# A change to a kernel

A Trainium2 kernel in raw Bass. Each change is traced through the code before it is run; then its result is given, and at the end why.

## The inputs

From the reference program:

~~~python
D_MODEL = 1024
BATCH = 1
SEQ = 512
DEPTH = 2
EPS = 1e-6
NEG_INF = -1e30
FORCED_SCORE = 1e9
NSA_HEADS = 8
NSA_KV_GROUPS = 2
NSA_HEAD_DIM = 64
CMP_BLOCK = 32
CMP_STRIDE = 16
CMP_HIDDEN = 256
SEL_BLOCK = 64
SEL_TOP_N = 16
WINDOW = 512
NSA_Q_BLOCK = 64
MLA_HEADS = 8
MLA_Q_RANK = 256
MLA_KV_RANK = 128
MLA_NOPE_DIM = 64
MLA_ROPE_DIM = 32
MLA_V_DIM = 64
ROPE_THETA = 10000.0
ATTN_Q_BLOCK = 128
REL_BUCKETS = 32
REL_MAX_DIST = 128
CONV_WIDTH = 3
D_FF = 2816
N_EXPERTS = 8
TOP_K = 2
D_FF_EXPERT = 1408
MOE_ROW_BLOCK = 256
NSA_Q_W = NSA_HEADS * NSA_HEAD_DIM
NSA_KV_W = NSA_KV_GROUPS * NSA_HEAD_DIM
NSA_GATE_W = NSA_HEADS * 3
EVEN_IN_SIZES = (NSA_Q_W,) + (NSA_KV_W,) * 6 + (NSA_GATE_W, MLA_Q_RANK, MLA_KV_RANK, MLA_ROPE_DIM)
EVEN_IN_W = sum(EVEN_IN_SIZES)
MIX_OUT_W = NSA_HEADS * NSA_HEAD_DIM + MLA_HEADS * MLA_V_DIM
CHUNK = 64
SSM_WIDTH = D_MODEL // 4
SSM_GROUP = 16
SSM_GROUPS = SSM_WIDTH // SSM_GROUP
SSM_STATE = 64
GMLP_WIDTH = D_MODEL // 4
def setup_inputs(seed=0):
    out = dict(first_inputs(seed))
    for name, value in second_inputs(seed + 1).items():
        if name != "x":
            out[name + "_2"] = value
    return out
def setup_inputs(seed=0):
    import zlib
    import numpy as np
    out = dict(_drawn_inputs(seed))
    spreads = {}
    factors = {'nsa_q_norm': 7.212,
     'nsa_k_norm': 3.805,
     'nsa_cmp_pos': 2.939,
     'mla_cq_norm': 3.705,
     'mla_ckv_norm': 3.895,
     'mla_q_norm': 4.744,
     'mla_k_norm': 5.407,
     'moe_b_router': 3.222,
     'attn_norm_g_2': 3.213,
     'ssm_a_re_2': 64.0,
     'ssm_a_im_2': 38.568,
     'ssm_log_dt_2': 40.048,
     'ssm_b_re_2': 53.88,
     'ssm_b_im_2': 53.64,
     'ssm_c_re_2': 54.096,
     'ssm_c_im_2': 54.704,
     'ssm_b_glu_2': 64.0,
     'gmlp_v_g_2': 8.0,
     'gmlp_b_s_2': 7.371,
     'q_norm_g_2': 8.0,
     'k_norm_g_2': 8.0,
     'lambda_k2_2': 3.829,
     'subln_g_2': 40.933,
     'ffn_norm_g_2': 4.272,
     'conv_b_2': 4.24}
    for name, (base, spread) in spreads.items():
        noise = np.random.default_rng([zlib.crc32(name.encode()), seed]).standard_normal(out[name].shape)
        drawn = base * np.exp(spread * noise) if base else spread * noise
        out[name] = jnp.asarray(drawn.astype(out[name].dtype))
    for name, factor in factors.items():
        out[name] = (out[name] * factor).astype(out[name].dtype)
    return out
~~~

## The kernel

This version passes the check below. Parts that the changes do not touch are left out, as marked.

~~~python
import math
from contextlib import ExitStack
import numpy as np
import concourse.bass as bass
from concourse import mybir
F32 = mybir.dt.float32
F32R = mybir.dt.float32r
I32 = mybir.dt.int32
U32 = mybir.dt.uint32
ALU = mybir.AluOpType
AXIS = mybir.AxisListType
ACT = mybir.ActivationFunctionType
P = 128
T = 512
NT = T // P
D = 1024
KD = D // P
HN, DH = 8, 64
NC = 31
QK = 96
FF = 2816
KF = FF // P
NE, FE = 8, 1408
KE = FE // P
CAP = 160
TAIL = CAP - P
SHARED = 6
VECS = 544
PER_BANK = 512 // CAP
L2 = 2
EPS = 1e-6
BIG = -1e30
BUCKETS, MAX_DIST = 32, 128
REV = T + P
BANKS = 8
HEAD_ROW = 6 * T + 32
S5_TABS = 3 * T
S5_MATS = 3 * P
# ... lines 39 to 45 stand in the diff
UNIT = SLOT // 4
UNITS = 6
ROUND = 12582912.0
TWO_PI_HI = 6.28125
TWO_PI_LO = 2 * math.pi - 6.28125
CONST = {}
_at = 0
for _name, _w in (("ident", P), ("eps", 1), ("one", 1), ("mean64", P), ("mean256", P), ("mean128", P), ("mean96", QK),
                  ("rotm", QK), ("rotd", P), ("bandm", T), ("bandd", T), ("cosm", T), ("sinm", T),
                  ("cosd", T), ("sind", T), ("maskb", 64), ("maskc", 8), ("iota", CAP), ("before", P), ("rows31", 1),
                  ("linit", L2), ("omli", L2)):
    CONST[_name] = (_at, _w)
    _at += _w
CONSTS = _at
EARLY = P + 2
def shape_constants():
    f = np.float32
    c = np.zeros((P, CONSTS), f)
    def put(name, a):
        at, w = CONST[name]
        a = np.asarray(a, f)
        c[:a.shape[0], at:at + w] = a
    put("ident", np.eye(P))
    put("mean64", np.kron(np.eye(2), np.full((64, 64), 1 / 64)))
    put("mean256", np.full((P, P), 1 / 256))
    put("mean128", np.full((P, P), 1 / 128))
    put("mean96", np.full((QK, QK), f(1) / f(96)))
    rotm, rotd = np.zeros((QK, QK)), np.zeros((P, P))
    for m, start, half in ((rotm, 64, 16), (rotd, 0, 32), (rotd, 64, 32)):
        for i in range(half):
            m[start + half + i, start + i] = -1
            m[start + i, start + half + i] = 1
    put("rotm", rotm)
    put("rotd", rotd)
    row, col = np.arange(P)[:, None], np.arange(T)[None, :]
    put("bandm", np.where(row + T - P - col >= 0, 0, -BIG))
# ... lines 82 to 117 left out
def build(nc, A, out, upto=99):
    ctx = ExitStack()
    with ctx:
# ... lines 121 to 147 left out
        small = sb("small", 642)
# ... lines 149 to 159 left out
        def region(base, *dims):
            n = int(np.prod(dims))
            ap = arena[:, base:base + n]
            if len(dims) == 2:
                return ap.rearrange("p (a b) -> p a b", a=dims[0])
            return ap
# ... lines 166 to 180 left out
        SCR = 22784
# ... lines 182 to 192 left out
        xn = region(SCR, 2, D)
        junk = region(SCR + 2 * D, D)
        sq = region(SCR, 3, T)
        rt = region(SCR + 3 * T, 2, T)
        cqT = region(SCR + 5 * T, 2, T)
        ckvT = region(SCR + 7 * T, T)
        s_buf = region(SCR, 3, T)
        p_buf = region(SCR + 3 * T, 3, T)
        pT_buf = region(SCR + 6 * T, 2, T)
        rp = region(18688, 2, T)
        rq = region(18688 + 2 * T, 2, T)
        rp2 = region(SCR + 5 * T, 2, T)
        rq2 = region(18688 + 4096 - 2 * T, 2, T)
        hid = region(0, KF, T)
        sg = region(SCR, 2, T)
        acc = region(SCR, 4, T)
        gg = region(SCR + 4 * T, 2, T)
        cs = region(SCR, 2, T)
        cu = region(SCR + 2 * T, 2, T)
        cacc = region(SCR + 4 * T, 2, T)
        hid_hi = hid_r[:, 0:KE * T].rearrange("p (k t) -> p k t", k=KE)
        hid_lo = hid_r[:, KE * T:2 * KE * T].rearrange("p (k t) -> p k t", k=KE)
        mix_hi, mix_lo = hid_hi, hid_lo
        unit_buf = unit_r[:, :].rearrange("p (u a n) -> p u a n", u=UNITS, a=2)
        unscaled = region(21504, 2, T)
        rows_in = region(0, 4, D)
        rows_out = region(4 * D, 2, D)
        sgE = region(6 * D, 2, CAP)
        zero_rows = region(21504, D)
        got = region(15360, 8, D)
        y_hi, y_lo = (y_r[:, 2 * D * a:2 * D * (a + 1)].rearrange("p (b d) -> p b d", b=2) for a in range(2))
        slotT = slot_r.rearrange("p (b t) -> p b t", b=2)
        xg = region(6 * D + 640, KD, CAP)
        hidE = region(6 * D + 1920, KE, CAP)
        yT = region(6 * D + 3680, KD, CAP)
        xn4 = region(11264, NT, D)
        onehot = {0: region(6 * D + 3680, NT, CAP), NE - 1: region(11264, NT, CAP)}
        uT = region(0, 2, T)
        ugv = region(1024, NT, T)
        qD = region(3072, 4, T)
        kD = region(5120, 4, T)
# ... lines 234 to 240 stand in the diff
        s5_mats = [mats0] + [region(13824 + 2 * S5_MATS * b, 6, P) for b in range(S5_BUFS - 1)]
        z_re, z_im, z_sum = (xnT[:, i, :] for i in range(3))
        turned = [xnT[:, 3 + i, :] for i in range(3)]
        out_parts = [xnT[:, 6, :], xnT[:, 7, :], region(16128, T)]
        s5_wide = region(15360, 2, D)
        s5_turned = region(17408, 8, 3 * P)
        s5_b = region(20480, 2, 256)
        s5_c = region(20992, 2, 256)
        tab_cos, tab_sin = region(15360, 4, T), region(17408, 4, T)
        tab_tmp = region(19456, 2, 4 * 256)
        tab_sum = region(19456, 4, T)
        tab_dif = region(23808, 4, T)
        wn = krT[:, :].rearrange("p (a b) -> p a b", a=4)
        wT = wT_buf[:, :].rearrange("p (a b) -> p a b", a=4)
        vn = region(21760, NT, 256)
        dead = CONST["bandm"][0]
        vgain = cst[:, dead:dead + 256]
        lamrow = cst[:, dead + 256:dead + 512].rearrange("p (a b) -> p a b", a=4)
        dead = CONST["cosm"][0] + 2 * S5_MATS
        subg = cst[:, dead:dead + P]
        lamjunk = cst[:, dead + P:dead + 2 * P]
        sgl = region(11264, 2, T)
        _s = [0]
        def small_cols(n, of=small):
            at = _s[0]
            _s[0] += n
            return small[:, at:at + n]
        ssq = small_cols(4)
        half_ms = small_cols(4)
        lnv = small_cols(4)
        rstd = small_cols(4)
        mx = small_cols(8)
        nmx = small_cols(8)
        psumsum = small_cols(8)
        coef = small_cols(8)
# ... lines 276 to 324 left out
        def wait_filled(eng, key):
            eng.wait_ge(*filled_sem(key))
            return bank(key)
        def drained_sem(key):
            return (over_drained if over(key) else bank_drained)[number[key] % BANKS]
        def wait_drained(eng, key):
            eng.wait_ge(drained_sem(key), number[key] // BANKS + 1)
# ... lines 332 to 395 left out
        def nsa_units(g):
            made_units = []
            for h in range(4 * g, 4 * g + 4):
                for b, kind in enumerate(("cmp", "sel", "win")):
                    made_units.append(dict(
# ... lines 401 to 405 left out
                        v=lambda kt, w, kind=kind: (vc[0:w, :] if kind == "cmp" else
                                                    vsw[0:w, kt, (0 if kind == "sel" else P):][:, 0:P]),
# ... lines 408 to 410 left out
        for h in range(8):
            mla_units.append(dict(
# ... lines 413 to 415 left out
                v=lambda kt, w, h=h: vm[:, kt, P * (h // 2):P * (h // 2) + P],
# ... lines 417 to 452 left out
        def _(pe):
# ... lines 454 to 546 left out
            def order(k0, kn, kh):
                steps_ = [(k, t) for k in range(k0, k0 + kn) for t in range(NT)]
                return steps_ if k0 + kn < kh else sorted(steps_, key=lambda s_: s_[1])
# ... lines 550 to 667 left out
            def attention(stage, first=-3, end=None):
                base, todo = steps[stage]
                for i in range(first, len(todo) if end is None else end):
# ... lines 671 to 680 left out
                    if 0 <= i + 1 < len(todo):
# ... lines 682 to 686 left out
                        for kt in range((n + P - 1) // P):
                            w = min(P, n - kt * P)
                            ins = pe.transpose(ps[0:w, kt * P:kt * P + P], p_buf[:, j % 3, kt * P:kt * P + w],
                                               c("ident"))
                        fill(ins, ("T", j))
                    if i >= 0:
# ... lines 693 to 698 left out
                        for kt in range(kts):
                            w = min(P, n - kt * P)
                            ins = pe.matmul(ps[:, 0:u["vw"]], pT_buf[0:w, j % 2, kt * P:kt * P + P],
                                            u["v"](kt, w), start=kt == 0, stop=kt == kts - 1)
# ... lines 703 to 1018 left out
            for l in range(L2):
# ... lines 1020 to 1035 left out
                                             (KD * P, KD, P, W[:, at + (h + 1) * P:at + (h + 2) * P]))
                    fmajor3((f"g2_{l}", g["name"], "raw", 0), mm2.us[2 * (h % 2):2 * (h % 2) + 2])
                normed(groups2(l), f"g2_{l}", mm2)
                s5_loads.append((len(chunks), l, 1, 8))
                def spatial_gate():
                    wait_drained(pe, ("wt", l))
                    for t in range(NT):
                        ps = claim(("sgu", l, t))
                        pe.wait_ge(S("vn_ready"), NT * l + t + 1)
                        for h in range(4):
                            ins = pe.matmul(ps[:, h * 64:(h + 1) * 64], wT[:, h, :], vn[:, t, h * 64:(h + 1) * 64],
                                            start=True, stop=True)
                        fill(ins, ("sgu", l, t))
                def state_in(i):
                    n = 8 * l + i
                    pe.wait_ge(s5_landed[i % S5_BUFS], 32 * (s5_nth(l, i) + 1))
                    for m in range(3):
                        ps = claim(("bu", l, i, m))
                        fill(pe.matmul(ps[:, :], s5_mats[i % S5_BUFS][:, m, :], uT[:, i // 4, :], start=True, stop=True),
                             ("bu", l, i, m))
                def state_out(i):
                    ps = claim(("yp", l, i))
                    pe.wait_ge(S("out_parts_ready"), 8 * l + i + 1)
                    for m in range(3):
                        ins = pe.matmul(ps[:, :], s5_mats[i % S5_BUFS][:, 5 - m, :], out_parts[m], start=m == 0,
                                        stop=m == 2)
                    fill(ins, ("yp", l, i))
                def score(m):
                    h, t = divmod(m, NT)
                    n = P * (t + 1)
                    for cc in range(2):
                        cp = slice(64 * cc, 64 * cc + 64)
                        ps = claim(("S2", l, m, cc))
                        fill(pe.matmul(ps[:, 0:n], qD[cp, h, t * P:(t + 1) * P], kD[cp, h, 0:n], start=True, stop=True),
                             ("S2", l, m, cc))
                def turn_probs(m):
# ... lines 1072 to 1078 stand in the diff
                    h, t = divmod(m, NT)
                    ps = claim(("O2", l, m))
                    wait_drained(pe, ("T2", l, m))
                    for kt in range(t + 1):
                        ins = pe.matmul(ps[:, 0:P], pT_buf[:, m % 2, kt * P:(kt + 1) * P],
# ... lines 1084 to 1091 stand in the diff
                        values(i - 1)
                def turn_tile(k):
                    if k >= 4:
                        pe.wait_ge(S("subln_done"), 4 * l + k - 3)
                    ps = claim(("mt", l, k))
                    for t in range(NT):
                        src = gate_out[:, k - 2, t * P:(t + 1) * P] if k < 4 else qD[:, k - 4, t * P:(t + 1) * P]
                        ins = pe.transpose(ps[:, t * P:(t + 1) * P], src, c("ident"))
                    fill(ins, ("mt", l, k))
                wait_drained(pe, ("u", l, 1))
                state_in(0)
                pe.wait_ge(S("rope_done"), 16 + 8 * (l + 1))
                wait_drained(pe, ("dn", f"vd{l}", 0, NT - 1))
                for i in range(8):
                    if i < 7:
                        state_in(i + 1)
                    if i == 0:
                        spatial_gate()
                    if i:
                        state_out(i - 1)
                    for m in range(LATE_AT[i], LATE_AT[i + 1]):
                        attend(m)
                        if m == 7:
                            turn_tile(4)
                        if m == 11:
                            turn_tile(5)
                state_out(7)
                attend(12)
                for k in (2, 3):
                    turn_tile(k)
                w = chunk((0, 2, 256, A["ssm_w_glu_2"][l]))
                attend(13)
                pe.wait_ge(S("yg_ready"), 2 * (l + 1))
                for m in range(2):
                    ps = claim(("glu", l, m))
                    for k in range(2):
# ... lines 1128 to 1202 left out
        def _(act):
# ... lines 1204 to 1208 left out
            def drain(ins, key):
                ins.then_inc(drained_sem(key), 1)
# ... lines 1211 to 1219 left out
            def norm_stage(s):
# ... lines 1221 to 1224 left out
                def scaled(t):
                    act.activation(xn_of(s, t), x[:, t, :], ACT.Copy, scale=rstd[:, t:t + 1])\
                       .then_inc(S("xn_scaled"), 1)
                ahead = NT if s == "od_ffn" else 2
                for t in range(NT):
# ... lines 1230 to 1234 left out
                    link(act.activation(lnv[:, t:t + 1], ssq[:, t:t + 1], ACT.Ln, scale=1.0 / D, bias=c("eps")))
                    link(act.activation(rstd[:, t:t + 1], lnv[:, t:t + 1], ACT.Exp, scale=-0.5))
# ... lines 1237 to 1244 left out
            def log_ms(t, bias):
                link(act.activation(lnv[:, t:t + 1], ssq[:, t:t + 1], ACT.Ln, scale=1.0 / D, bias=bias))
            def rstd_and_rows(s, last, bias):
# ... lines 1248 to 1251 left out
                act.activation(rstd, lnv, ACT.Exp, scale=-0.5).then_inc(S("rstd_ready"), 1)
                ps = wait_filled(act, ("rb", s))
                drain(act.activation(rstd_rows(s), ps[:, :], ACT.Copy), ("rb", s))
            def norm_added(s):
# ... lines 1256 to 1259 left out
                link(act.activation(half_ms, ssq, ACT.Identity, scale=1.0 / D, bias=c("eps")))
# ... lines 1261 to 1278 left out
            def round_tile(dst):
                src = whole[:, rounded[0] % 2, :]
                rounded[0] += 1
                act.activation(dst, src, ACT.Copy).then_inc(S("tile_rounded"), 1)
            def round_input(s, t, half):
                name, g0 = norm_gain[s]
                ps = wait_filled(act, ("nt", s, t, half))
                for k in range(4):
                    ins = act.activation(x_hi[:, 4 * half + k, t * P:(t + 1) * P], ps[:, k * P:(k + 1) * P], ACT.Copy,
                                         scale=vcol(name, g0 + 4 * half + k))
# ... lines 1289 to 1291 left out
            def normed(groups, tag, pre):
                ln_exp_table()
                for i in range(len(groups) + 1):
# ... lines 1295 to 1309 left out
                    if i >= 1:
# ... lines 1311 to 1320 left out
                        act.activation(rt[0:r, n % 2, 0:w], rt[0:r, n % 2, 0:w], ACT.Exp, scale=-0.5)\
                           .then_inc(S("rms_ready"), 1)
                        rt_n[0] += 1
            def attention(stage, first=-2, end=None):
                base, todo = steps[stage]
                for i in range(first, len(todo) if end is None else end):
                    if i + 2 < len(todo):
# ... lines 1328 to 1333 left out
                        act.activation(p_buf[:, j % 3, 0:n], s_buf[:, j % 3, 0:n], ACT.Exp, scale=-1.0,
                                       bias=nmx[:, j % 8:j % 8 + 1], accum_out=psumsum[:, j % 8:j % 8 + 1])\
                           .then_inc(S("probs_ready"), 1)
                    if 0 <= i + 1 < len(todo):
# ... lines 1338 to 1345 left out
                        drain(act.activation(pT_buf[0:w, j % 2, 0:kts * P], ps[0:w, 0:kts * P], ACT.Copy), ("T", j))
            def turn_mix(s, tiles, first):
                for t in range(NT):
                    for half in range((tiles + 3) // 4):
# ... lines 1350 to 1352 left out
                        act.activation(mix_hi[:, k0:k0 + n, t * P:(t + 1) * P],
                                       ps[:, 0:n * P].rearrange("p (k q) -> p k q", k=n), ACT.Copy)\
                           .then_inc(S("rows_rounded"), 1)
            norm_stage("ev_mix")
            for h in range(HN):
                for a, w in ((0, 512), (512, REV - 512)):
                    ps = wait_filled(act, ("t5", h, a))
                    drain(act.activation(t5rows[:, h, a:a + w], ps[:, 0:w], ACT.Copy), ("t5", h, a))
# ... lines 1361 to 1363 left out
            def pre1(g):
# ... lines 1365 to 1369 left out
                if g["name"] == "kw":
                    for kv in range(2):
                        for gr in range(2):
# ... lines 1373 to 1375 left out
                            act.activation(z[0:64, :], ps[0:64, :], ACT.Copy)
                            drain(act.activation(z[64:128, 0:T - 1], ps[64:128, 1:T], ACT.Copy), key)
                elif g["name"] == "cq":
                    for t in range(NT):
                        ps = wait_filled(act, ("vs", t))
                        act.activation(vsw[:, t, :], ps[:, 0:256], ACT.Copy)
                        drain(act.activation(gat[:, t * 24:(t + 1) * 24], ps[:, 256:280], ACT.Sigmoid), ("vs", t))
                elif g["name"] == "kc":
                    ps = wait_filled(act, ("kr",))
                    drain(act.activation(krT[64:96, :], ps[64:96, :], ACT.Copy), ("kr",))
# ... lines 1386 to 1390 left out
                elif g["name"] == "mq0":
                    ps = wait_filled(act, ("vcr",))
                    drain(act.activation(vc[0:NC, :], ps[0:NC, 0:P], ACT.Copy), ("vcr",))
            normed(groups1, "g1", pre1)
            for t in range(NT):
                ps = wait_filled(act, ("vm", t))
                drain(act.activation(vm[:, t, :], ps[:, :], ACT.Copy), ("vm", t))
# ... lines 1398 to 1431 left out
            for j in range(KD):
                if j == 1:
                    act.wait_ge(S("log_dt_in"), 16)
                    act.activation(s5("dt")[0:64], log_dt[0:64, 0:L2 * 16:2], ACT.Exp).then_inc(S("s5_dt"), 1)
                    act.activation(s5("dt")[64:P], log_dt[64:P, 1:L2 * 16:2], ACT.Exp).then_inc(S("s5_dt"), 1)
                if j == 4:
                    act.wait_ge(S("s5_args"), 1)
                    act.activation(s5("r"), s5("redt"), ACT.Exp).then_inc(S("s5_exp"), 1)
# ... lines 1440 to 1448 left out
            act.activation(edl, dlt, ACT.Exp).then_inc(S("top2_exp"), 1)
            def gather(e):
                for k0 in range(0, KD, PER_BANK):
                    ps = wait_filled(act, ("xg", e, k0))
                    for k in range(k0, min(KD, k0 + PER_BANK)):
                        ins = act.activation(xg[:, k, :], ps[:, (k - k0) * CAP:(k - k0 + 1) * CAP], ACT.Copy,
                                             scale=vcol("od_ffn_norm", k))
# ... lines 1456 to 1467 left out
            def turn_y(e, half):
                cols = slice(half * 512, (half + 1) * 512)
                if e == NE - 1:
                    for b, w in ((0, P), (1, TAIL)):
# ... lines 1472 to 1474 left out
                        act.activation(y_hi[0:w, b, cols], ps[0:w, :], ACT.Copy).then_inc(S("y_rounded"), 1)
# ... lines 1476 to 1478 left out
                for b, w in ((0, P), (1, TAIL)):
                    key = ("yb", e, half, b)
                    ps = wait_filled(act, key)
                    drain(act.activation(rows_out[0:w, b, cols], ps[0:w, :], ACT.Copy), key)
# ... lines 1483 to 1487 left out
            def turn_s5(q):
                if q:
                    act.wait_ge(S(f"mats_stored{(q - 1) // 2}"), 16 * ((q - 1) % 2 + 1))
                for i in range(4):
                    key = ("s5x", q, i)
                    ps = wait_filled(act, key)
                    drain(act.activation(s5_turned[:, 4 * (i % 2):4 * (i % 2) + 4, (i // 2) * P:(i // 2 + 1) * P],
                                         ps[:, :].rearrange("p (a b) -> p a b", a=4), ACT.Copy,
                                         scale=-1.0 if q % 2 else 1.0), key)
            gather(0)
            for e in range(NE):
# ... lines 1499 to 1501 left out
                for m0 in range(0, KD, PER_BANK):
                    n = min(KD, m0 + PER_BANK) - m0
                    ps = wait_filled(act, ("yt", e, m0))
                    drain(act.activation(yT[:, m0:m0 + n, :], ps[:, 0:n * CAP].rearrange("p (k n) -> p k n", k=n),
                                         ACT.Copy), ("yt", e, m0))
# ... lines 1507 to 1509 left out
                elif e == S5_ROUNDS:
                    for b, w in ((0, P), (1, TAIL)):
                        ps = wait_filled(act, ("oh", b))
                        if b:
                            act.wait_ge(S("tails_clear"), 3)
                        drain(act.activation(slotT[0:w, b, :], ps[0:w, :], ACT.Copy), ("oh", b))
            turn_y(NE - 1, 1)
            n_tokens = act.value_load(most_i[0:1, 0:1], min_val=0, max_val=T)
            with act.If(n_tokens > CAP):
                for t in range(NT):
                    wait_drained(act, ("dn", f"moe{NE - 1}", 1, t))
                pair[0], pair_keys[:] = 0, []
                for e in range(NE):
                    silu_pairs(f"over{e}", KE)
                for t in range(NT):
                    wait_drained(act, ("dn", f"over{NE - 1}", 1, t))
            if upto <= 5:
                return
            act.wait_ge(S(f"tabs_stored{L2 - 1}"), 16 * 6)
            for l in range(L2):
                (norm_added if l else norm_results)(f"at{l}")
                act.wait_ge(S("rstd_ready"), SPLIT_NORMS.index(f"at{l}") + 1)
                for s, dst in ((f"ugv{l}", ugv), (f"vd{l}", vD)):
                    for t in range(NT):
                        key = ("dn", s, 0, t)
                        ps = wait_filled(act, key)
                        drain(act.activation(dst[:, t, :], ps[:, :], ACT.Copy, scale=rstd[:, t:t + 1]), key)
                ln_exp_table()
                wait_drained(act, ("dn", f"ugv{l}", 0, NT - 1))
                for t in range(NT):
                    link(act.activation(s5("junk"), ugv[:, t, 256:512], ACT.Square, accum_out=ssq[:, t:t + 1]))
                link(act.activation(lnv, ssq, ACT.Ln, scale=1.0 / 256, bias=c("eps")))
                act.activation(s5("rstd"), lnv, ACT.Exp, scale=-0.5).then_inc(S("v_rms"), 1)
                ps = wait_filled(act, ("wt", l))
                drain(act.activation(wT, ps[:, :].rearrange("p (a b) -> p a b", a=4), ACT.Copy), ("wt", l))
                act.wait_ge(S("lam_sums"), l + 1)
                act.activation(lam[:, 2:4], lam[:, 0:2], ACT.Exp).then_inc(S("lam_exp"), 1)
                normed(groups2(l), f"g2_{l}", lambda g: None)
                def probs(m):
# ... lines 1549 to 1563 stand in the diff
                    if m >= 2:
                        wait_filled(act, ("O2", l, m - 2))
                    ps = wait_filled(act, ("T2", l, m))
                    drain(act.activation(pT_buf[:, m % 2, 0:n], ps[:, 0:n], ACT.Copy), ("T2", l, m))
                def take_values(m):
                    h, t = divmod(m, NT)
                    at = 2 * (m % 4)
                    ps = wait_filled(act, ("O2", l, m))
                    if m:
                        wait_drained(act, ("O2", l, m - 1))
                    act.activation(qD[:, h, t * P:(t + 1) * P], ps[:, 0:P], ACT.Copy, scale=coef[:, at:at + 1])
                    drain(act.activation(lamjunk, ps[:, 0:P], ACT.Square, scale=coef[:, at:at + 1],
                                         accum_out=sub_s[:, m:m + 1]), ("O2", l, m))
                    if t == NT - 1:
                        wait_drained(act, ("O2", l, m))
                        cols = slice(4 * h, 4 * h + 4)
# ... lines 1580 to 1587 stand in the diff
                        copy_turned(i)
                    if i >= 1:
                        take_values(i - 1)
# ... lines 1591 to 1597 stand in the diff
                    if i == 11:
                        round_late(5)
                for k in (2, 3):
                    round_late(k)
                wait_drained(act, ("yp", l, 7))
                for a in range(2):
                    act.activation(yg[:, a, :], yg[:, a, :], ACT.Gelu_apprx_tanh).then_inc(S("yg_ready"), 1)
                for m in range(2):
                    ps = wait_filled(act, ("glu", l, m))
                    drain(act.activation(sgl[:, m, :], ps[:, :], ACT.Sigmoid, bias=vcol("ssm_b_glu_2", 2 * l + m)),
                          ("glu", l, m))
                ln_exp_table()
                attend(13)
                for m in range(2):
                    act.wait_ge(S("y_gated"), 2 * l + m + 1)
                    act.activation(mix_hi[:, m, :], yg[:, m, :], ACT.Copy).then_inc(S("y_parted"), 1)
                attend(14)
                round_late(6)
                attend(15)
                attend(16)
                round_late(7)
                if upto <= 6 + 2 * l:
                    return
                norm_added(f"ff{l}")
                for half in range(2):
                    a0, a1 = KE * half, KE * (half + 1)
                    for j in range(a0, a1 + 1):
                        if j < a1:
                            n = KF * l + j
                            for a in range(2):
                                wait_drained(act, ("up", f"ffn2_{l}", j, a))
                                if n >= 2:
                                    act.wait_ge(S("gated"), n - 1)
                                f = 22 * a + j
                                act.activation(acc[:, 2 * a + n % 2, :], unscaled[:, a, :], ACT.Identity,
                                               scale=vcol("conv_w_2", 132 * l + 88 + f),
# ... lines 1634 to 1643 left out
        def _(pool):
# ... lines 1645 to 1770 left out
            for q in range(S5_ROUNDS):
# ... lines 1772 to 1791 left out
                else:
                    for m in range(2):
                        for a in range(2):
                            cc = s5_c[:, l, P * m + 64 * a:P * m + 64 * a + 64]
                            ins = pool.tensor_tensor(
                                s5_wide[:, m, a * 512:(a + 1) * 512].rearrange("p (g c) -> p g c", g=8),
                                cc.unsqueeze(1).broadcast_to([P, 8, 64]),
# ... lines 1799 to 1837 left out
                        pool.tensor_tensor(tab_cos[:, :, n:2 * n], tab_cos[:, :, n:2 * n], ta, ALU.subtract)
                        tt(tab_sin[:, :, n:2 * n], tab_sin[:, :, n:2 * n], tb, ALU.add)
                    tt(tab_dif, tab_sin, tab_cos, ALU.subtract)
                    tt(tab_sum, tab_sin, tab_cos, ALU.add)
                    for m, tab in enumerate((tab_cos, tab_dif, tab_sum)):
                        pool.dma_start(s5_dram[l, 4 * half:4 * half + 4, :, m * T:(m + 1) * T]
                                       .rearrange("j p n -> p j n"), tab).then_inc(S(f"tabs_stored{l}"), 16)
            pool.wait_ge(S(f"tabs_stored{L2 - 1}"), 16 * 6)
            pool.memset(got, 0.0).then_inc(S("got_clear"), 1)
            pool.wait_ge(S("got_clear"), 1)
            for half in range(2):
                pool.wait_ge(S(f"rows_out{half}"), 32 * (NE - 1))
            for a in range(2):
                for t in range(NT):
                    i = a * NT + t
                    pool.indirect_dma_start(got[:, i, :], None, results_dram[0:(NE - 1) * CAP, :],
                                            bass.IndirectOffsetOnAxis(row_of[:, i:i + 1], 0),
                                            bounds_check=(NE - 1) * CAP - 1, oob_is_err=False)\
                        .then_inc(S(f"got{i}"), 16)
            if upto <= 5:
                return
            for l in range(L2):
                if l:
                    wait_drained(pool, ("up", f"ffn2_{l - 1}", KF - 1, 1))
                pool.dma_start(wn, A["gmlp_w_s_2"][l].rearrange("h i j -> i h j")).then_inc(S("gmlp_in"), 16)
                pool.dma_start(vgain, A["gmlp_v_g_2"][l:l + 1, :].broadcast_to([P, 256])).then_inc(S("gmlp_in"), 16)
                for i, name in enumerate(("lambda_q1_2", "lambda_k1_2", "lambda_q2_2", "lambda_k2_2")):
                    pool.dma_start(lamrow[:, i, :], A[name][l:l + 1, :].broadcast_to([P, 64])).then_inc(S("gmlp_in"), 16)
                pool.dma_start(subg, A["subln_g_2"][l:l + 1, :].broadcast_to([P, P])).then_inc(S("gmlp_in"), 16)
                pool.wait_ge(S("gmlp_in"), 16 * 7 * (l + 1))
                pool.memset(wn[0:64, :, 64:128], 0.0).then_inc(S("wn_ready"), 1)
                if l == 0:
                    pool.wait_ge(S("results_added"), 2 * NT)
                split(f"in{l}")
                split(f"qk{l}", 6)
                rotary(groups2(l), f"g2_{l}", lambda l=l: split(f"qk{l}", 2))
# ... lines 1874 to 1880 stand in the diff
                    if i >= 0:
                        pool.wait_ge(S("scan_done"), n + 1)
                        if n:
                            pool.wait_ge(S("out_parts_ready"), n)
                        pool.tensor_tensor(z_sum, z_re, z_im, ALU.add).then_inc(S("z_sum_ready"), 1)
                    if i < 7:
                        wait_drained(pool, ("bu", l, i + 1, 0))
                        pool.tensor_tensor(turned[1], turned[0], turned[1], ALU.add).then_inc(S("bu_turned"), 1)
                        pool.tensor_tensor(turned[2], turned[0], turned[2], ALU.subtract).then_inc(S("bu_turned"), 1)
                    if i >= 0:
                        for m in range(max(0, LATE_AT[i] + 1), LATE_AT[i + 1] + 1):
                            merge_maps(m)
                for m in range(LATE_AT[8] + 1, UNITS_LATE):
                    merge_maps(m)
                wait_filled(pool, ("mt", l, 3))
                pool.wait_ge(S("y_split"), 2 * (l + 1))
                split(f"out2_{l}")
                if upto <= 6 + 2 * l:
                    return
                split(f"ff{l}")
                if upto <= 7 + 2 * l:
                    return
        @block.vector
        def _(dve):
            n_link = [0]
            def link(ins):
                n_link[0] += 1
                ins.then_inc(S("dve_chain"), 1)
                dve.wait_ge(S("dve_chain"), n_link[0])
            def drain(ins, key):
                ins.then_inc(drained_sem(key), 1)
            link(dve.memset(relb[32:33, :], 1.0))
            dve.wait_ge(S("rel_in"), 32)
            dve.tensor_copy(relw[0:33, :, :], relb[0:33, :].unsqueeze(2).broadcast_to([33, 8, P]))\
               .then_inc(S("t5_in"), 1)
            for a, n in ((0, 4), (4, 1)):
# ... lines 1917 to 2026 left out
            def attention(stage, first=-3, end=None):
                base, todo = steps[stage]
                for i in range(first, len(todo) if end is None else end):
                    if i + 3 < len(todo):
# ... lines 2031 to 2037 left out
                        drain(dve.tensor_tensor_reduce(out=s_buf[:, j % 3, 0:n], in0=ps[:, 0:n], in1=bias_of(u, t),
                                                       scale=1.0, scalar=3e38, op0=ALU.add, op1=ALU.min,
                                                       accum_out=nmx[:, j % 8:j % 8 + 1]), key)
                    if i >= 0:
                        u, t = todo[i]
                        j = base + i
                        if i % 2 == 0:
                            dve.wait_ge(S("probs_ready"), j + 2)
                            pair_cf, gates = coef[:, j % 8:j % 8 + 2], gates_of(u, t)
# ... lines 2047 to 2049 left out
                        cf = coef[:, j % 8:j % 8 + 1]
# ... lines 2051 to 2310 left out
            for l in range(L2):
# ... lines 2312 to 2318 left out
                for a in range(2):
                    ins = dve.tensor_tensor_reduce(out=lamjunk[:, 64 * a:64 * a + 64], in0=lamrow[:, 2 * a, :], in1=lamrow[:, 2 * a + 1, :],
                                                   scale=1.0, scalar=0.0, op0=ALU.mult, op1=ALU.add,
# ... lines 2322 to 2328 left out
                        dve.wait_ge(S("scan_done"), n)
                    for part, m, tab in ((0, 2, 0), (1, 1, 1), (2, 0, 2)):
                        key = ("bu", l, i, m)
                        ps = wait_filled(dve, key)
                        drain(dve.tensor_tensor(turned[part], ps[:, :], tabs[:, tab, :], ALU.mult), key)
                def scan(i):
                    n = 8 * l + i
                    rb = s5("r")[:, n:n + 1].broadcast_to([P, T])
                    if n:
                        dve.wait_ge(S("out_parts_ready"), n)
                        dve.wait_ge(S("z_sum_ready"), n)
                    dve.wait_ge(S("bu_turned"), 2 * n + 1)
                    dve.tensor_tensor_scan(z_re, rb, turned[1], 0.0, ALU.mult, ALU.add)
                    dve.wait_ge(S("bu_turned"), 2 * n + 2)
                    dve.tensor_tensor_scan(z_im, rb, turned[2], 0.0, ALU.mult, ALU.add).then_inc(S("scan_done"), 1)
                def turn_out(i):
                    n = 8 * l + i
                    tabs = s5_tabs[i % S5_BUFS]
                    dve.wait_ge(S("scan_done"), n + 1)
                    if i:
                        wait_filled(dve, ("yp", l, i - 1))
                    dve.tensor_tensor(out_parts[1], z_re, tabs[:, 1, :], ALU.mult)
                    dve.tensor_tensor(out_parts[2], z_im, tabs[:, 2, :], ALU.mult)
                    dve.wait_ge(S("z_sum_ready"), n + 1)
                    dve.tensor_tensor(out_parts[0], z_sum, tabs[:, 0, :], ALU.mult).then_inc(S("out_parts_ready"), 1)
                turn_in(0)
                dve.wait_ge(S("lam_exp"), l + 1)
                tt(lam[:, 4:5], lam[:, 2:3], lam[:, 3:4], ALU.subtract)
                tt(lam[:, 4:5], lam[:, 4:5], c("linit")[:, l:l + 1], ALU.add)
                link(dve.tensor_scalar(lam[:, 5:6], lam[:, 4:5], -1.0, None, ALU.mult))
                link(dve.tensor_tensor(subg, subg, c("omli")[:, l:l + 1].broadcast_to([P, P]), ALU.mult))
                dve.wait_ge(S("v_rms"), l + 1)
                dve.wait_ge(S("rope_done"), 16 + 8 * (l + 1))
                for t in range(NT):
                    dve.scalar_tensor_tensor(out=vn[:, t, :], in0=ugv[:, t, 256:512], scalar=s5("rstd")[:, t:t + 1],
# ... lines 2364 to 2381 stand in the diff
                       .then_inc(S("ratio_ready"), 1)
                def subln(h):
                    dve.wait_ge(S("sub_rms"), 4 * l + h + 1)
                    for t in range(NT):
                        o = qD[:, h, t * P:(t + 1) * P]
                        ins = dve.scalar_tensor_tensor(out=o, in0=o, scalar=sub_r[:, 4 * h + t:4 * h + t + 1],
                                                       in1=subg, op0=ALU.mult, op1=ALU.mult)
                    ins.then_inc(S("subln_done"), 1)
                def rest_late(k):
                    ps = wait_filled(dve, ("mt", l, k))
                    rows_n[0] += 1
                    dve.wait_ge(S("rows_rounded"), rows_n[0])
# ... lines 2394 to 2401 stand in the diff
                        subln((i - 5) // 4)
                    if i == 7:
                        rest_late(4)
                    if i == 11:
                        rest_late(5)
                for i in range(8):
                    scan(i)
                    if i < 7:
                        turn_in(i + 1)
                    if i == 0:
                        for t in range(NT):
                            ps = wait_filled(dve, ("sgu", l, t))
                            for h in range(4):
                                hs = slice(h * 64, (h + 1) * 64)
                                at = t * P + (h % 2) * 64
                                ins = dve.scalar_tensor_tensor(out=gate_out[:, h // 2, at:at + 64], in0=ps[:, hs],
                                                               scalar=vcol("gmlp_b_s_2", 4 * l + h), in1=ugv[:, t, hs],
                                                               op0=ALU.add, op1=ALU.mult)
                            drain(ins, ("sgu", l, t))
                    a0 = LATE_AT[i]
                    attend(a0)
                    turn_out(i)
                    if i:
                        add_y(l, i - 1)
                    for m in range(a0 + 1, LATE_AT[i + 1]):
                        attend(m)
                add_y(l, 7)
                attend(12)
                for k in (2, 3):
                    rest_late(k)
                attend(13)
                for m in range(2):
                    wait_drained(dve, ("glu", l, 1))
                    dve.tensor_tensor(yg[:, m, :], yg[:, m, :], sgl[:, m, :], ALU.mult).then_inc(S("y_gated"), 1)
                for m in range(2):
# ... lines 2437 to 2498 left out
~~~

## The check

Each version is built for the chip and then run in the instruction-level simulator with its race detector on. The run must end, and the outputs must be finite and agree with the reference within bounds. A version can fail by a data race, a semaphore race, a deadlock, NaN or inf, wrong values, a read of memory that it has not written, or a refusal by the build. The simulator fills memory that was never written with NaN and refuses most reads of bytes that still belong to an earlier tile. The race detector takes semaphore waits and drains, with what follows from them, as order. Queue order serves between TensorE's matmuls and transposes, except in the row-tile case below; on another engine it does not order a compute instruction's write after an earlier compute instruction's read, whatever the distance. It also counts as data races, when nothing orders them, two engines on one PSUM bank and 32-partition quadrant, reads included; two matmuls from different row tiles of one tiling mode into one bank and quadrant; and two Pool instructions in which different Q7 cores both read or both write the same 16 partitions, the cores being counted from each operand's start partition. A wait on an engine's compute instruction covers its earlier compute instructions. Most reads of SBUF or PSUM bytes last written under another tensor's name are refused, padding included.

## Change 1, to the kernel above

~~~diff
--- before.py
+++ after.py
@@ -39,7 +39,7 @@
 S5_ROW = S5_TABS + 2 * S5_MATS
 S5_ROUNDS = 2 * L2
 S5_BUFS = 3
-LATE_AT = (-2, 0, 2, 4, 6, 8, 10, 11, 12)
+LATE_AT = (-3, -1, 1, 3, 5, 7, 9, 11, 12)
 UNITS_LATE = 4 * NT
 SLOTS = 5
 SLOT = KD * 256
@@ -234,7 +234,7 @@
         vD = region(7168, NT, T)
         yg = region(17408, 2, T)
         gate_out = region(18688, 2, T)
-        late_p = region(SCR, 6, T)
+        late_p = [region(SCR + T * i, T) for i in range(6)] + [region(21760 + T * i, T) for i in range(2)]
         late_lo = [hid_r[:, at:at + T] for at in (10240, 10752, 9216, 9728, 5120, 5632, 6144, 6656)]
         s5_tabs = [region(9216 + 3 * T * b, 3, T) for b in range(S5_BUFS)]
         mats0 = cst[:, CONST["cosm"][0]:CONST["cosm"][0] + 2 * S5_MATS].rearrange("p (m n) -> p m n", m=6)
@@ -1072,7 +1072,7 @@
                     ps = claim(("T2", l, m))
                     pe.wait_ge(S("maps_merged"), UNITS_LATE * l + m + 1)
                     for kt in range(m % NT + 1):
-                        ins = pe.transpose(ps[:, kt * P:(kt + 1) * P], late_p[:, 2 * (m % 3), kt * P:(kt + 1) * P],
+                        ins = pe.transpose(ps[:, kt * P:(kt + 1) * P], late_p[2 * (m % 4)][:, kt * P:(kt + 1) * P],
                                            c("ident"))
                     fill(ins, ("T2", l, m))
                 def values(m):
@@ -1084,8 +1084,8 @@
                                         vD[:, kt, h * P:(h + 1) * P], start=kt == 0, stop=kt == t)
                     fill(ins, ("O2", l, m))
                 def attend(i):
-                    if i + 2 < UNITS_LATE:
-                        score(i + 2)
+                    if i + 3 < UNITS_LATE:
+                        score(i + 3)
                     if i >= 0:
                         turn_probs(i)
                     if i >= 1:
@@ -1549,15 +1549,15 @@
                     for cc in range(2):
                         wait_drained(act, ("S2", l, m, cc))
                         n = P * (m % NT + 1)
-                        s_, at = 2 * (m % 3) + cc, 2 * (m % 4) + cc
-                        act.activation(late_p[:, s_, 0:n], late_p[:, s_, 0:n], ACT.Exp, scale=-1.0,
+                        s_, at = 2 * (m % 4) + cc, 2 * (m % 4) + cc
+                        act.activation(late_p[s_][:, 0:n], late_p[s_][:, 0:n], ACT.Exp, scale=-1.0,
                                        bias=nmx[:, at:at + 1], accum_out=psumsum[:, at:at + 1])\
                            .then_inc(S("late_probs"), 1)
                 def scale_map(m):
                     n = P * (m % NT + 1)
-                    s_, at = 2 * (m % 3) + 1, 2 * (m % 4) + 1
+                    s_, at = 2 * (m % 4) + 1, 2 * (m % 4) + 1
                     act.wait_ge(S("ratio_ready"), UNITS_LATE * l + m + 1)
-                    act.activation(late_p[:, s_, 0:n], late_p[:, s_, 0:n], ACT.Copy, scale=coef[:, at:at + 1])\
+                    act.activation(late_p[s_][:, 0:n], late_p[s_][:, 0:n], ACT.Copy, scale=coef[:, at:at + 1])\
                        .then_inc(S("map_scaled"), 1)
                 def copy_turned(m):
                     n = P * (m % NT + 1)
@@ -1580,8 +1580,8 @@
                         link(act.activation(sub_l[:, cols], sub_s[:, cols], ACT.Ln, scale=1.0 / P, bias=c("eps")))
                         act.activation(sub_r[:, cols], sub_l[:, cols], ACT.Exp, scale=-0.5).then_inc(S("sub_rms"), 1)
                 def attend(i):
-                    if i + 2 < UNITS_LATE:
-                        probs(i + 2)
+                    if i + 3 < UNITS_LATE:
+                        probs(i + 3)
                     if 0 <= i + 1 < UNITS_LATE:
                         scale_map(i + 1)
                     if 0 <= i < UNITS_LATE:
@@ -1591,7 +1591,7 @@
                 def round_late(k):
                     ps = wait_filled(act, ("mt", l, k))
                     act.activation(mix_hi[:, k, :], ps[:, :], ACT.Copy).then_inc(S("rows_rounded"), 1)
-                for i in range(-2, 13):
+                for i in range(-3, 13):
                     attend(i)
                     if i == 7:
                         round_late(4)
@@ -1874,7 +1874,7 @@
                 def merge_maps(m):
                     n = P * (m % NT + 1)
                     pool.wait_ge(S("map_scaled"), UNITS_LATE * l + m + 1)
-                    a, b = (late_p[:, 2 * (m % 3) + cc, 0:n] for cc in range(2))
+                    a, b = (late_p[2 * (m % 4) + cc][:, 0:n] for cc in range(2))
                     pool.tensor_tensor(a, a, b, ALU.add).then_inc(S("maps_merged"), 1)
                 for i in range(-1, 8):
                     n = 8 * l + i
@@ -2364,18 +2364,20 @@
                                              in1=vgain, op0=ALU.mult, op1=ALU.mult).then_inc(S("vn_ready"), 1)
                 def maxima(m):
                     n = P * (m % NT + 1)
-                    if m >= 3:
-                        wait_filled(dve, ("T2", l, m - 3))
+                    if m >= 4:
+                        wait_filled(dve, ("T2", l, m - 4))
                     for cc in range(2):
                         key = ("S2", l, m, cc)
                         at = 2 * (m % 4) + cc
                         ps = wait_filled(dve, key)
-                        drain(dve.tensor_tensor_reduce(out=late_p[:, 2 * (m % 3) + cc, 0:n], in0=ps[:, 0:n],
+                        drain(dve.tensor_tensor_reduce(out=late_p[2 * (m % 4) + cc][:, 0:n], in0=ps[:, 0:n],
                                                        in1=c("bandd")[:, T - n:T], scale=1.0, scalar=3e38, op0=ALU.add,
                                                        op1=ALU.min, accum_out=nmx[:, at:at + 1]), key)
                 def ratio(m):
                     at = 2 * (m % 4)
                     dve.wait_ge(S("late_probs"), 2 * (UNITS_LATE * l + m) + 2)
+                    if m >= 4:
+                        wait_drained(dve, ("O2", l, m - 4))
                     link(dve.reciprocal(coef[:, at:at + 2], psumsum[:, at:at + 2]))
                     dve.scalar_tensor_tensor(out=coef[:, at + 1:at + 2], in0=coef[:, at + 1:at + 2], scalar=lam[:, 5:6],
                                              in1=psumsum[:, at:at + 1], op0=ALU.mult, op1=ALU.mult)\
@@ -2394,8 +2396,8 @@
                     drain(dve.tensor_tensor(late_lo[k], ps[:, :], mix_hi[:, k, :].bitcast(F32), ALU.subtract),
                           ("mt", l, k))
                 def attend(i):
-                    if i + 2 < UNITS_LATE:
-                        maxima(i + 2)
+                    if i + 3 < UNITS_LATE:
+                        maxima(i + 3)
                     if 0 <= i + 1 < UNITS_LATE:
                         ratio(i + 1)
                     if i >= 5 and i % 4 == 1:
~~~

### Trace

1. The diff in order.
- `LATE_AT` becomes (-3,-1,1,3,5,7,9,11,12). It places attention units between S5 steps on PE, DVE and Pool.
- `late_p` becomes a list of eight 512-column buffers: six at SCR = 22784, two at 21760.
- PE `turn_probs` reads `late_p[2*(m%4)]`. PE `attend` scores i+3.
- ACT `probs` and `scale_map` use m%4. `attend` runs `probs(i+3)` and its loop starts at -3.
- Pool `merge_maps` uses m%4.
- DVE `maxima` waits for T2 of m-4 and writes m%4. `ratio` adds a wait on the drain of O2 m-4. `attend` runs `maxima(i+3)`.

2. Trip coverage.
- PE: i=0 runs -3,-2 (S0,S1); i=1 runs -1,0 (S2,S3,T0); i=2 runs 1,2; i=6 runs 9,10; i=7 runs 11; then 12, 13 and the rest.
- DVE takes `a0` and then `range(a0+1, LATE_AT[i+1])`: the same units. ACT runs -3..12, then 13..16.
- Pool: i=0 gives `range(0,0)`, i=1 gives 0,1, i=2 gives 2,3, i=6 gives 10,11, i=7 gives 12, the tail 13..15. All 16 units are merged once.

3. Who else owns columns 21760..22783? `late_p[6]` is 21760..22271 and `late_p[7]` is 22272..22783. `vn = region(21760, NT, 256)` is exactly the same range, so does `maxima(3)` overwrite `vn` while PE reads it? DVE runs `wait_filled(dve, ("sgu", l, t))` for t=0..3 at i=0, and `maxima(3)` comes in `attend(0)` at i=1. The fill of sgu 3 covers all four tiles' reads. DVE's own `vn` writes precede that fill through `vn_ready`. This overlap closes.

4. Other names on that range.
- `rq2` starts at 18688+4096-1024 = 21760. DVE waits `rope_done` 16+8(l+1) before it writes `vn`.
- `got` spans 15360..23551. `vn` already replaces it, behind the norm and rotary work of layer 0.
- `unscaled` is 21504..22527, in the feed-forward. Its `up` products come from PE after T2 15, which read `late_p[6]` after `maps_merged` 16. Merge 15 is also the last read of `late_p[7]`. The writer's line is left out, but ACT waits for the drain of `up` before it reads `unscaled`.
- `gate_out` ends at 19711, `yg` at 18431, `s5_tabs` at 13823, the extra mats at 15359. No printed live buffer meets the new one.

5. Slot reuse. `maxima(4)` rewrites `late_p[0]` and `[1]`, and `nmx` 0,1. It first waits for T2 0, which follows `maps_merged` 1, `map_scaled` 1 and ACT's `probs(0)`. So PE's read, Pool's reads and ACT's reads are all behind it. `maxima(15)` waits for T2 11, both on slot 3. For m=3 no wait is needed within the layer, since slot 3 is fresh after step 3.

6. Statistics columns, at 2*(m%4).
- `psumsum`: ACT `probs(4)` in `attend(1)` rewrites what DVE `ratio(0)` read. ACT's `scale_map(0)` in `attend(-1)` waited `ratio_ready` 1, whose increment is on the last reader.
- `coef`: `ratio(4)` rewrites the column that `take_values(0)` reads. The new `wait_drained(dve, ("O2", l, 0))` is met by the drain on the later of the two reads. `scale_map(0)` is earlier on ACT. The reciprocal is linked before the next instruction.

7. Can the new wait hang? `ratio(4)` is in DVE `attend(3)`. O2 0 is filled in PE `attend(1)` after T2 1, which needs merge 1. That needs `scale_map(1)` in ACT `attend(0)` and `ratio(1)` in DVE `attend(0)`. Its drain is in ACT `attend(1)`, needing `maxima(4)` and `ratio(2)` from DVE `attend(1)`. All precede DVE `attend(3)`. At m=15, `ratio` in `attend(14)` needs O2 11, drained in ACT `attend(12)`. No cycle.

8. Does Pool hold up the scan? At i=1 Pool does z_sum and both turned adds before merges 0 and 1. Merge 1 needs `ratio(1)`, after `maxima(3)`, which needs S2 3 from PE `attend(0)`, claimed before T2 0. DVE `scan(2)` needs only the turned adds and z_sum of step 1. At i=6, merge 11 needs `ratio(11)` in DVE `attend(10)`; `scan(7)` needs only adds made before the merges. Both open.

9. PSUM banks, counting layer claims from bu0=0.
- Start: bu0 0-2, bu1 3-5, sgu 6-9, S0 10-11, S1 12-13, bu2 14-16, yp0 17, S2 18-19, S3 20-21, T0 22, bu3 23-25. bu3's last claim needs key 17, yp0, drained by `add_y(0)` at DVE i=1; nothing there waits for bu3.
- i=2: yp1 26, S4 27-28, T1 29, O0 30, S5 31-32, T2 33, O1 34. O0 needs T0, drained in ACT `attend(0)`. O1 needs yp1, drained by `add_y(1)` after DVE `attend(1)` and `turn_out(2)`, neither needing O1.
- i=3: the last bu4 claim (37) needs T1, yp2 (38) needs O0, T3 (41) needs T2 2, O2 2 (42) needs O1. Each is drained in an earlier ACT unit.

10. Tiles 4 and 5. Unit 7 is now the first of i=5. DVE's `rest_late(4)` sits before `turn_out(5)` and waits for mt 4. PE makes mt 4 after `attend(7)`, before `state_out(5)`. Its claim needs the first bu6 key, drained by `turn_in(6)` earlier at i=5. `subln(0)` is in DVE `attend(5)`, after `take_values(3)` in ACT `attend(4)`. T8 follows mt 4 and needs yp4, drained by `add_y(4)` once DVE passes unit 7. For unit 11, `turn_out(7)` follows `rest_late(5)`, and PE transposes tile 5 before `state_out(7)`. In `attend(12)`, the second S15 claim needs yp6, drained by `add_y(6)` at i=7. The tail is free too.

11. Operands. The new buffers are F32 arena slices on 128 partitions like the old ones, so engine legality and written name stay the same. m=3 has n=512, exactly one buffer. `maxima` writes 0:n before `probs`, `scale_map`, `merge_maps` and the transpose read the same 0:n, so nothing unwritten is read. Arena size does not grow.

12. Weighing. The riskiest access is the `maxima(3)` write over `vn`, closed by DVE's four sgu fill waits at i=0. Next is the `coef` rewrite, closed by the new O2 drain wait. The bank order shows no cycle. The remaining doubt is in left-out lines, such as the load queue or an unseen region at 21760. The forecast is that the version passes.

Verdict before the run: it passes the check (chance of passing: 88 in 100).

### Result

The version passed the check. It also gave the right result on a Trainium2 chip.

## Why change 1 passed

A near version failed with a data race:

~~~text
RaceCondition: Single-core race (core 0)
WRITE(small) without proper synchronization with prior op READ(small) which is Activation instruction #1030, but this WRITE is only synchronized with Activation instructions through #1028.
Prior Instruction I-21651 : ACT Activation out=[dt.float32@cst_set+2754:[[4272, 128], [1, 128]], dt.float32@small_set+601:[[642, 128], [1, 1]]] in=[dt.float32@bank4_set:[[512, 128], [1, 128]], 0, dt.float32@small_set+40:[[642, 128], [1, 1]], 0] func=ActivationFunctionType.Square  update:S[bank_drained4]++1
[cut]
~~~

From that version to this one:

~~~diff
--- before.py
+++ after.py
@@ -235,5 +235,5 @@
         yg = region(17408, 2, T)
         gate_out = region(18688, 2, T)
-        late_p = [region(SCR + T * i, T) for i in range(6)] + [region(19712 + T * i, T) for i in range(2)]
+        late_p = [region(SCR + T * i, T) for i in range(6)] + [region(21760 + T * i, T) for i in range(2)]
         late_lo = [hid_r[:, at:at + T] for at in (10240, 10752, 9216, 9728, 5120, 5632, 6144, 6656)]
         s5_tabs = [region(9216 + 3 * T * b, 3, T) for b in range(S5_BUFS)]
@@ -2377,4 +2377,6 @@
                     at = 2 * (m % 4)
                     dve.wait_ge(S("late_probs"), 2 * (UNITS_LATE * l + m) + 2)
+                    if m >= 4:
+                        wait_drained(dve, ("O2", l, m - 4))
                     link(dve.reciprocal(coef[:, at:at + 2], psumsum[:, at:at + 2]))
                     dve.scalar_tensor_tensor(out=coef[:, at + 1:at + 2], in0=coef[:, at + 1:at + 2], scalar=lam[:, 5:6],
~~~

The place most easily broken is `coef`, which still has four column pairs, `at = 2 * (m % 4)`. `ratio(4)` rewrites the pair that ACT's `take_values(0)` reads as `scale=coef[:, at:at + 1]`.

In the earlier kernel the wait on `late_probs` protected it. There `probs(4)` ran in ACT `attend(2)`, after `take_values(0)` in `attend(1)`, and the check's text says that a wait on an engine's compute instruction covers its earlier compute instructions. With `probs(i + 3)`, `probs(4)` runs in `attend(1)` ahead of `take_values(0)`, so the same wait no longer reaches that read. The added `wait_drained(dve, ("O2", l, m - 4))` does, because the drain sits on the later read, the Square.

The near version lacks those two lines. It also puts the two extra buffers at 19712, but they lie in the arena and not in `small`, which the message names. Its message shows a READ of `small` at column 40 by a Square that updates `bank_drained4`. Counting `small_cols` (4+4+4+4+8+8+8) puts `coef` at column 40, so the read is `take_values` for a unit with m % 4 = 0. The write is synchronized only through #1028, short of #1030. The part of the message that is shown does not name the writer. The wait that the repair adds stands directly before the writes of `coef` in `ratio`, and the other changed line does not touch `small`, so the writer is `ratio`.

The new buffers at 21760 lie exactly on `vn`. DVE's `wait_filled(dve, ("sgu", l, t))` for all four tiles comes before `maxima(3)`.

The trace in hindsight. The forecast was right. Step 6 decided it, by tying the rewrite of `coef` in `ratio` to the drain of O2 m-4, and step 7 showed that the new wait can be met. Step 6 did not say why the wait became necessary, namely that `probs(m)` now precedes `take_values(m - 4)`. Step 4 rests partly on the left-out writer of `unscaled`, and step 10's "The tail is free too" was asserted without a count. The pass settles for the checker the doubts of step 12 about the load queue and unseen regions at 21760. The separate chip run gave the right result.

To carry over. When a software pipeline is run one unit further ahead, recheck each rotated buffer whose depth stays the same: a wait on an earlier stage may have covered a late reader only because that stage used to be issued after it.
